# A change to a kernel

A Trainium2 kernel in raw Bass. Each change is traced through the code before it is run; then its result is given, and at the end why.

## The inputs

From the reference program:

~~~python
D_MODEL = 2048
BATCH = 1
SEQ = 256
DEPTH = 1
MLA_HEADS = 16
MLA_QK_DIM = 128
MLA_V_DIM = 128
MLA_Q_RANK = 512
MLA_KV_RANK = 256
IDX_HEADS = 16
IDX_DIM = 64
IDX_TOPK_MAX = 256
Q_BLOCK = 128
GLA_HEADS = 4
GLA_KEY_DIM = D_MODEL // 2
GLA_VAL_DIM = D_MODEL
GLA_GATE_RANK = 16
GLA_GATE_TAU = 16.0
GLA_CHUNK = 64
FFN_HIDDEN = -(-8 * D_MODEL // (3 * 256)) * 256
N_MIXERS = 2
DEEPNORM_ALPHA = (2 * DEPTH) ** 0.25
DEEPNORM_BETA = (8 * DEPTH) ** -0.25
NORM_EPS = 1e-5
kernel_name = "hybrid_dsa_gla_deepnorm"
_drawn_inputs = setup_inputs
def setup_inputs(seed: int = 0) -> dict:
    key = jax.random.key(seed)
    ks = iter(jax.random.split(key, 64))
    def nrm(shape, scale):
        return jax.random.normal(next(ks), shape, jnp.float32) * scale
    def gain(n):
        return 1.0 + nrm((n,), 0.02)
    D, F = D_MODEL, FFN_HIDDEN
    beta = DEEPNORM_BETA
    inp = {"x": nrm((BATCH, SEQ, D), 1.0)}
    inp["l0_w_in"] = nrm((D, MLA_Q_RANK + MLA_KV_RANK + IDX_DIM + IDX_HEADS), D ** -0.5)
    inp["l0_q_norm"] = gain(MLA_Q_RANK)
    inp["l0_kv_norm"] = gain(MLA_KV_RANK)
    inp["l0_w_uq"] = nrm((MLA_Q_RANK, MLA_HEADS * MLA_QK_DIM), MLA_Q_RANK ** -0.5)
    inp["l0_w_qidx"] = nrm((MLA_Q_RANK, IDX_HEADS * IDX_DIM), MLA_Q_RANK ** -0.5)
    inp["l0_w_uk"] = nrm((MLA_HEADS, MLA_QK_DIM, MLA_KV_RANK), MLA_KV_RANK ** -0.5)
    inp["l0_w_uv"] = nrm((MLA_HEADS, MLA_KV_RANK, MLA_V_DIM), MLA_KV_RANK ** -0.5)
    inp["l0_w_out"] = nrm((MLA_HEADS * MLA_V_DIM, D), beta * (MLA_HEADS * MLA_V_DIM) ** -0.5)
    inp["l0_ln1_g"] = gain(D)
    inp["l0_ln1_b"] = nrm((D,), 0.02)
    inp["l0_ffn_gate"] = nrm((D, F), D ** -0.5)
    inp["l0_ffn_up"] = nrm((D, F), D ** -0.5)
    inp["l0_ffn_down"] = nrm((F, D), beta * F ** -0.5)
    inp["l0_ln2_g"] = gain(D)
    inp["l0_ln2_b"] = nrm((D,), 0.02)
    inp["l1_w_in"] = nrm((D, 2 * GLA_KEY_DIM + 2 * GLA_VAL_DIM + GLA_GATE_RANK), D ** -0.5)
    inp["l1_w_gk_up"] = nrm((GLA_GATE_RANK, GLA_KEY_DIM), GLA_GATE_RANK ** -0.5)
    inp["l1_b_gk"] = nrm((GLA_KEY_DIM,), 0.1)
    inp["l1_head_norm"] = gain(GLA_VAL_DIM // GLA_HEADS)
    inp["l1_w_out"] = nrm((GLA_VAL_DIM, D), beta * GLA_VAL_DIM ** -0.5)
    inp["l1_ln1_g"] = gain(D)
    inp["l1_ln1_b"] = nrm((D,), 0.02)
    inp["l1_ffn_gate"] = nrm((D, F), D ** -0.5)
    inp["l1_ffn_up"] = nrm((D, F), D ** -0.5)
    inp["l1_ffn_down"] = nrm((F, D), beta * F ** -0.5)
    inp["l1_ln2_g"] = gain(D)
    inp["l1_ln2_b"] = nrm((D,), 0.02)
    return inp
def setup_inputs(seed=0):
    import zlib
    import numpy as np
    out = dict(_drawn_inputs(seed))
    spreads = {}
    factors = {'l0_q_norm': 5.219,
     'l0_kv_norm': 8.0,
     'l0_ln1_g': 2.674,
     'l0_ln1_b': 2.734,
     'l0_ln2_g': 2.791,
     'l0_ln2_b': 2.75}
    for name, (base, spread) in spreads.items():
        noise = np.random.default_rng([zlib.crc32(name.encode()), seed]).standard_normal(out[name].shape)
        drawn = base * np.exp(spread * noise) if base else spread * noise
        out[name] = __import__('jax').numpy.asarray(drawn.astype(out[name].dtype))
    for name, factor in factors.items():
        out[name] = (out[name] * factor).astype(out[name].dtype)
    return out
~~~

## The kernel

This version passes the check below. Parts that the changes do not touch are left out, as marked.

~~~python
from contextlib import ExitStack
import numpy as np
import concourse.bass as bass
from concourse import mybir
F32 = mybir.dt.float32
F32R = mybir.dt.float32r
ACT = mybir.ActivationFunctionType
ALU = mybir.AluOpType
AX = mybir.AxisListType
P = 128
D = 2048
S = 256
TOK = S // P
KD = D // P
Q_RANK = 512
KV_RANK = 256
IDX_DIM = 64
IDX_HEADS = 16
HEADS = 16
HD = 128
TOPK = min(256, S // 4)
FFN = 5632
KF = FFN // P
ALPHA = 2.0 ** 0.25
EPS = 1e-5
ATTN_SCALE = HD ** -0.5
IDX_SCALE = (IDX_HEADS ** -0.5) * (IDX_DIM ** -0.5)
W_IN = Q_RANK + KV_RANK + IDX_DIM + IDX_HEADS
KQ = Q_RANK // P
KV = KV_RANK // P
GH = 4
GROUPS = HEADS // GH
KEYS = S + P
MASKED = 1e30
NOT_CAUSAL = -3.0e38
TAKEN = -3.4e38
NOT_TAKEN = -3.2e38
RAW_ELEMS = 2048
HALF = RAW_ELEMS // 2
RING = 4
IN_COLS = S + W_IN
IN_SLOTS = 7
IN_RING = 3
IN_HELD = 6
IN_CUT = S + Q_RANK
TWO_PARTS = 4
IN_SPLITS = KD + TWO_PARTS
WARM = 5
TURN_AT = 2
TURN_OUT = (4, 5, 6, 7)
R_QIDX = IN_SPLITS // 2
R_GROUP = 12
R_OUT = R_GROUP + 2 * GROUPS
R_FFN = R_OUT + KD
R_DOWN = R_FFN + 2 * KF
POOL_NORM = HEADS - GH
EARLY = 6
TILE_AFTER = (6, 10)
PIECE_OF = {s: s + EARLY for s in range(4 * GROUPS - EARLY)}
MORE = range(2 * R_GROUP + 4, 2 * R_GROUP + 8)
SPLIT_OF = {s: 2 * R_GROUP + 10 + s for s in range(10)}
SPLIT_OF.update({13: 2 * R_OUT + 4, 15: 2 * R_OUT + 5, 17: 2 * R_OUT + 6, 18: 2 * R_OUT + 7})
RELU = 3
CHUNKS = D // 512
LAST_ORDER = (3, 0, 1, 2)
GC = 512
COL_GROUPS = D // GC
OUT_K = HALF // GC
OUT_HALVES = KD // OUT_K
DOWN_K = (2, 1) * 4 + (2, 2) * 8
DOWN_BLOCKS = len(DOWN_K) // 2
DOWN_K0 = tuple(sum(DOWN_K[:h]) for h in range(len(DOWN_K)))
HELD = len(DOWN_K) - 2 * RING
M_PIECE = (1, 1, 2, 2)
M_PER_GROUP = sum(M_PIECE)
M_GROUP = 4
M_OUT = M_GROUP + GROUPS * M_PER_GROUP
M_DOWN = M_OUT + COL_GROUPS
def first_bank(s):
    g, j = divmod(s, 4)
    return M_GROUP + M_PER_GROUP * g + sum(M_PIECE[:j])
FC = 2 * P
TILES = FFN // FC
TILE_HALVES = KD // 2
GU_EARLY = 5
T1_CHUNKS = (2, 3, 0, 1)
T1_HALVES = (4, 5, 6, 7, 0, 1, 2, 3)
USED_FFN = KD - 1 + (OUT_HALVES - 1) * COL_GROUPS
USED_DOWN = USED_FFN + 3 + (TILE_HALVES - 1) * (TILES - 1)
AFTER_IN = {R_QIDX: IN_SPLITS - 3, R_QIDX + 1: IN_SPLITS - 2, R_QIDX + 2: IN_SPLITS, R_QIDX + 3: IN_SPLITS}
def in_parts(k):
    if k < TWO_PARTS:
        return (2 * k, 0, IN_CUT), (2 * k + 1, IN_CUT, IN_COLS)
    return ((k + TWO_PARTS, 0, IN_COLS),)
def fills(r):
    return (r - R_QIDX) // RING + 1
def layer_kernel(nc, a):
    ctx = ExitStack()
    with ctx:
        def sb(name, shape, dt=F32):
            return ctx.enter_context(nc.sbuf_tensor(name, shape, dt))
        def sem(name):
            return ctx.enter_context(nc.semaphore(name))
# ... lines 104 to 107 left out
        act_t = sb("act_t", [P, KD, 2, S], F32R)
        base_r = nc.sbuf_base
        hid_t = sb("hid_t", [P, KF, 2, S], F32R)
        xn = sb("xn", [P, TOK, D])
        ident = sb("ident", [P, P])
        diag = sb("diag", [P, P])
        sig = sb("sig", [P, TOK, FC])
        hid = sb("hid", [P, TOK, FC])
        turned = sb("turned", [P, 2, S])
        stats = sb("stats", [P, TOK, COL_GROUPS * 6])
        small = sb("small", [P, 28])
        def at(base):
            offset = [base]
            def place(name, shape, dt=F32):
                t = nc.alloc_sbuf_tensor_at(name, shape, dt, offset=offset[0])
                offset[0] += int(np.prod(shape[1:])) * 4
                return t
            return place
        place = at(base_a)
# ... lines 127 to 146 left out
        down_hi = place("down_hi", [P, RING, HALF], F32R)
        down_lo = place("down_lo", [P, RING, HALF], F32R)
# ... lines 149 to 159 left out
        PROJ = Q_RANK + KV_RANK + 2 * IDX_DIM + IDX_HEADS
# ... lines 161 to 167 left out
        masked = place("masked", [P, P])
        rms_g = place("rms_g", [P, KQ + KV])
        ln1_rows = at(base_r + (KF * 2 * S - 2 * D) * 4)("ln1_rows", [P, 2, D])
        ln2_rows = at(base_a)("ln2_rows", [P, 2, D])
        ssq = small[:, 0:4]
        rms_v = small[:, 4:8]
        rstd4 = small[:, 8:12]
        rms_r = small[:, 24:28]
        mean_var = small[:, 12:16]
        ln_v = small[:, 16:18]
        ln_s = small[:, 18:20]
        ln_r = small[:, 20:22]
        table_in = sb("table_in", [P, 2])
        row_min = sb("row_min", [P, 2, TOK])
        row_sum = sb("row_sum", [P, 2, TOK])
        row_inv = sb("row_inv", [P, 2, TOK])
        acc = ctx.enter_context(nc.psum_tensor("acc", [P, 4, 512], F32))
        tp = ctx.enter_context(nc.psum_tensor("tp", [P, 4, 512], F32))
        raw_full = [sem(f"raw_full{i}") for i in range(RING)]
        in_first = sem("in_first")
        in_full = [sem(f"in_full{i}") for i in range(IN_SLOTS)]
        warm_set = sem("warm_set")
        table_set = sem("table_set")
# ... lines 191 to 194 left out
        out_done = sem("out_done")
# ... lines 196 to 204 left out
        proj_q0_done = sem("proj_q0_done")
        proj_q1_done = sem("proj_q1_done")
        proj_t = sem("proj_t")
        c_hi = sem("c_hi")
        c_lo = sem("c_lo")
        in_q_full = sem("in_q_full")
        in_kv_full = sem("in_kv_full")
        acc_full = sem("acc_full")
        acc_t0_full = sem("acc_t0_full")
        taken = sem("taken")
        logits_full = sem("logits_full")
        relu_done = sem("relu_done")
        score_step = sem("score_step")
        mask_set = sem("mask_set")
        mask_done = sem("mask_done")
        top_step = sem("top_step")
        bias_raw = sem("bias_raw")
        bias_done = sem("bias_done")
        qk_full = sem("qk_full")
# ... lines 224 to 227 left out
        prob_done = sem("prob_done")
        pt_full = sem("pt_full")
        pt_done = sem("pt_done")
        pv_full = sem("pv_full")
        o_hi = sem("o_hi")
        o_lo = sem("o_lo")
        res_done = sem("res_done")
        stat_done = sem("stat_done")
        aggr_done = sem("aggr_done")
        var_done = sem("var_done")
        sqrt_done = sem("sqrt_done")
        diag_done = sem("diag_done")
        shift_full = sem("shift_full")
        y_gained = sem("y_gained")
        rstd_done = sem("rstd_done")
        x1_scaled = sem("x1_scaled")
        x1_done = sem("x1_done")
        xt_full = sem("xt_full")
        xt_hi = sem("xt_hi")
# ... lines 247 to 255 left out
        y_done = sem("y_done")
# ... lines 257 to 260 left out
        def flat(name):
            return a[name].rearrange("n p e -> (n p) e")
        w_out_rows, w_gu_rows, w_down_rows = flat("w_out"), flat("w_gu"), flat("w_down")
        def used_out(g, h):
            n = OUT_HALVES - 1
            return (pe_used, KD - 1 + n * g + h + 1) if h < n else (acc_full, M_OUT + g + 1)
        def used_ffn(i, h):
            n = TILE_HALVES - 1
            return (pe_used, USED_FFN + 3 + n * (i - 1) + h + 1) if h < n else (ffn_full, i + 1)
        def hid_of(i, x):
            tile = hid_flat[:, bass.ds(i * 4 * S, 4 * S)].rearrange("p (c x s) -> p c x s", c=2, x=2)
            return tile[:, :, x, :]
        def used_down(g, h):
            n = len(DOWN_K) - 1
            return (pe_used, USED_DOWN + n * g + h + 1) if h < n else (acc_full, M_DOWN + g + 1)
        def split_place(v):
            return (more_hi, more_lo) if v in MORE else (w_hi, w_lo)
        def before_split(v):
            if v < 2 * R_QIDX + RING or v in MORE:
                return None
            return used_static(v - RING if v - RING not in MORE else v - 2 * RING)
        values = (v_a[:, 0, :, :], v_a[:, 1, :, :], v_b)
        def used_static(v):
            if v < 2 * R_GROUP:
                return acc_full, v - 2 * R_QIDX + 1
            if v < 2 * R_OUT:
                return acc_full, first_bank(v - 2 * R_GROUP + 1)
            return used_out(*divmod(v - 2 * R_OUT, OUT_HALVES))
        @block.sync
        def _(sp):
            def load(r, slot, dst_elems, src):
                sp.wait_ge(lo_done, AFTER_IN.get(r, 2 * r - 6) if isinstance(r, int) else 2 * r - 6)
                sp.dma_start(raw[:, slot, 0:dst_elems], src).then_inc(raw_full[slot], 16)
            sp.dma_start(raw_in[:, 0, 0:IN_CUT], a["x_w"][0][:, 0:IN_CUT]).then_inc(in_first, 16)
            sp.dma_start(raw_in[:, 0, IN_CUT:IN_COLS], a["x_w"][0][:, IN_CUT:IN_COLS]).then_inc(in_full[0], 16)
            for k in range(1, KD):
                if k >= IN_SLOTS:
                    sp.wait_ge(lo_done, in_parts(k - IN_SLOTS)[-1][0] + 1)
                sp.dma_start(raw_in[:, k % IN_SLOTS, :], a["x_w"][k]).then_inc(in_full[k % IN_SLOTS], 16)
            def rows(dst, first, full):
                for n in range(2):
                    row = a["ln_rows"][first + n:first + n + 1, :].broadcast_to([P, D])
                    sp.dma_start(dst[:, n, :], row).then_inc(full, 16)
            for n in range(2):
                load(R_QIDX + n, (R_QIDX + n) % RING, RAW_ELEMS, a["w_qidx"][n])
            for g in range(GROUPS):
                r = R_GROUP + 2 * g
                load(r, r % RING, RAW_ELEMS, a["w_uq"][g])
                load(r + 1, (r + 1) % RING, RAW_ELEMS, a["w_ukv"][g])
                if g == 0:
                    sp.dma_start(xn[:], a["x"].rearrange("(t p) d -> p t d", p=P)).then_inc(xn_full, 16)
            with sp.Fori(0, COL_GROUPS) as g:
                for j in range(RING):
                    load(R_OUT + RING * g + j, j, RAW_ELEMS,
                         w_out_rows[bass.ds(g * P, P), j * RAW_ELEMS:(j + 1) * RAW_ELEMS])
            sp.wait_ge(pv_full, HEADS)
            rows(ln1_rows, 0, ln1_rows_full)
            with sp.Fori(0, TILES) as i:
                for j in range(RING):
                    load(R_FFN + RING * i + j, j, RAW_ELEMS,
                         w_gu_rows[bass.ds(i * P, P), j * RAW_ELEMS:(j + 1) * RAW_ELEMS])
            def load_down(g, b):
                k0, k1 = DOWN_K0[2 * b], DOWN_K0[2 * b] + DOWN_K[2 * b] + DOWN_K[2 * b + 1]
                load(R_DOWN + DOWN_BLOCKS * g + b, b % RING, (k1 - k0) * GC,
                     w_down_rows[bass.ds(g * P, P), k0 * GC:k1 * GC])
            for b in range(RING):
                load_down(0, b)
            sp.wait_ge(ffn_full, TILES)
            rows(ln2_rows, 2, ln2_rows_full)
            for b in range(RING, DOWN_BLOCKS):
                load_down(0, b)
            with sp.Fori(1, COL_GROUPS) as g:
                for b in range(DOWN_BLOCKS):
                    load_down(g, b)
            def store(t, c):
                sp.dma_start(a["out"][t * P:(t + 1) * P, c * 512:(c + 1) * 512],
                             xn[:, t, c * 512:(c + 1) * 512]).then_inc(out_done, 16)
            for t in range(TOK):
                for n, c in enumerate(range(CHUNKS) if t == 0 else LAST_ORDER):
                    sp.wait_ge(y_done, CHUNKS * t + n + 1)
                    store(t, c)
            sp.wait_ge(out_done, 16 * 8)
        @block.scalar
        def _(act):
            def load_table(func):
                act.activation(table_in[:, 1:2], table_in[:, 0:1], func)
            act.wait_ge(table_set, 1)
            load_table(ACT.Sqrt)
            def hi_in(k):
                slot = k % IN_SLOTS
                for v, c0, c1 in in_parts(k):
# ... lines 352 to 359 left out
                    else:
                        dst = held_hi[:, k - KD + IN_HELD, c0:c1]
                    act.activation(dst, raw_in[:, slot, c0:c1], ACT.Copy).then_inc(hi_done, 1)
            def hi_static(v):
                r, half = divmod(v, 2)
                if half == 0:
                    act.wait_ge(raw_full[r % RING], 16 * fills(r))
                if before_split(v) is not None:
                    act.wait_ge(*before_split(v))
                act.activation(split_place(v)[0][:, v % RING, :], raw[:, r % RING, half * HALF:(half + 1) * HALF],
                               ACT.Copy).then_inc(hi_done, 1)
            def take(m, dst):
                act.wait_ge(acc_full, m + 1)
                src = acc[:, m % 4, :]
                if len(dst.shape) == 3:
                    src = src.rearrange("p (n s) -> p n s", s=S)
                act.activation(dst, src, ACT.Copy).then_inc(taken, 1)
            def take_qidx(m):
                take(m, qidx_t[:, 2 * m:2 * m + 2, :])
            def take_piece(s):
                g, j = divmod(s, 4)
                m = first_bank(s)
                if j < 2:
                    take(m, q_t[:, g % 2, 2 * j:2 * j + 2, :])
                elif j == 2:
                    for n in range(2):
                        take(m + n, k_t[:, g % 2, 2 * n:2 * n + 2, :])
                else:
                    for t in range(TOK):
                        take(m + t, values[g % 3][:, t, :])
# ... lines 390 to 393 left out
            def square(n, src, width):
                if n > 0:
                    act.wait_ge(ssq_done, n)
                act.activation(sq[:, 0:width], src, ACT.Square,
                               accum_out=ssq[:, n:n + 1]).then_inc(ssq_done, 1)
            c_kv, c_idx = Q_RANK, Q_RANK + KV_RANK
            c_end = c_idx + 2 * IDX_DIM + IDX_HEADS
            def take_kv(t):
                act.wait_ge(in_kv_full, t + 1)
                act.activation(proj[:, t, c_kv:c_idx + IDX_DIM], acc[:, 2 * t + 1, 0:KV_RANK + IDX_DIM],
                               ACT.Copy).then_inc(proj_done, 1)
                act.activation(proj[:, t, c_idx + IDX_DIM:c_end], acc[:, 2 * t + 1, KV_RANK:W_IN - Q_RANK],
                               ACT.Copy).then_inc(proj_done, 1)
                act.wait_ge(proj_done, 2 * t + 1)
                square(TOK + t, proj[:, t, c_kv:c_idx], KV_RANK)
# ... lines 409 to 418 left out
            def c_hi_step(n):
                act.wait_ge(proj_t, n + 1)
                dst = cq_t[:, n, 0, :] if n < KQ else ckv_t[:, n - KQ, 0, :]
                act.activation(dst, tp[:, n % 4, (n // 4) * S:(n // 4 + 1) * S], ACT.Copy,
                               scale=rms_g[:, n:n + 1]).then_inc(c_hi, 1)
# ... lines 424 to 461 left out
            for s in range(HEADS + 4):
# ... lines 463 to 465 left out
                if 3 <= s < HEADS + 3:
                    act.wait_ge(pt_full, s - 2)
                    act.activation(prob_t[:, (s - 3) % 2, :], tp[:, 2, 0:KEYS], ACT.Copy).then_inc(pt_done, 1)
                if s < HEADS:
                    for t in range(TOK):
# ... lines 471 to 477 left out
                if s in SPLIT_OF:
                    hi_static(SPLIT_OF[s])
            def hi_loop(used, raw_count, half, slot, n=HALF, first=None):
                first = half * n if first is None else first
                if half == 0:
                    act.wait_ge(raw_full[slot], 16 * raw_count)
                act.wait_ge(*used)
                act.activation(w_hi[:, (2 * slot + half) % RING, 0:n], raw[:, slot, first:first + n],
                               ACT.Copy).then_inc(hi_done, 1)
            def out_half(h, g):
                hi_loop(used_out(g, h - 4) if h >= 4 else used_out(g - 1, h + 4), fills(R_OUT + h // 2) + g,
                        h % 2, h // 2)
            with act.Fori(1, COL_GROUPS - 1) as g:
                for h in range(OUT_HALVES):
                    out_half(h, g)
            def hi_static_to(dst, used, r, half):
                if half == 0:
                    act.wait_ge(raw_full[r % RING], 16 * fills(r))
                if used is not None:
                    act.wait_ge(*used)
                act.activation(dst, raw[:, r % RING, half * HALF:(half + 1) * HALF], ACT.Copy).then_inc(hi_done, 1)
            for h in range(OUT_HALVES):
                r = R_OUT + RING * (COL_GROUPS - 1) + h // 2
                if h < RING:
                    hi_static_to(out_hi[:, h, :], None, r, h % 2)
                else:
                    hi_static_to(w_hi[:, h - RING, :], used_out(COL_GROUPS - 2, h), r, h % 2)
            for j in range(GU_EARLY):
                hi_static_to(gu_hi[:, j, :], None, R_FFN + j // 2, j % 2)
            def sqrt_step(t, n):
                act.wait_ge(var_done, n)
                act.activation(ln_s[:, t:t + 1], ln_v[:, t:t + 1], ACT.Sqrt).then_inc(sqrt_done, 1)
            def turned_hi(t, n):
                c = T1_CHUNKS[n] if t == 1 else n
                act.wait_ge(xt_full, CHUNKS * t + n + 1)
                src = tp[:, c, :].rearrange("p (k s) -> p k s", s=P)
                act.activation(act_t[:, 4 * c:4 * c + 4, 0, t * P:(t + 1) * P], src, ACT.Copy).then_inc(xt_hi, 1)
            def late_hi(h):
                hi_static_to(w_hi[:, h % RING, :], used_out(COL_GROUPS - 1, h), R_FFN + h // 2, h % 2)
            load_table(ACT.Sqrt)
            sqrt_step(0, 1)
            turned_hi(0, 0)
            turned_hi(0, 1)
            turned_hi(0, 2)
            late_hi(5)
            turned_hi(0, 3)
            late_hi(6)
            late_hi(7)
            sqrt_step(1, 2)
            for n in range(CHUNKS):
                turned_hi(1, n)
            def silu_step(i, c):
                act.wait_ge(ffn_full, i + 1)
                act.activation(sig[:], acc[:, 2 * c:2 * c + 2, 0:FC], ACT.Silu).then_inc(ffn_sig, 1)
            def hid_hi(i):
                act.wait_ge(ffn_turned, i + 1)
                act.activation(hid_of(i, 0), turned[:], ACT.Copy).then_inc(ffn_hi, 1)
            def ffn_tile(i, c):
                for h in range(TILE_HALVES):
                    used = used_ffn(i - 1, h + RING) if h < RING else used_ffn(i, h - RING)
                    hi_loop(used, fills(R_FFN + h // 2) + i, h % 2, h // 2)
                    if h == 3:
                        silu_step(i - 1, 1 - c)
                    if h == 6:
                        hid_hi(i - 1)
            ffn_tile(1, 1)
            with act.Fori(1, TILES // 2) as i:
                ffn_tile(2 * i, 0)
                ffn_tile(2 * i + 1, 1)
            def down_half(h, g):
                n = len(DOWN_K)
                used = used_down(g, h - 4) if h >= 4 else \
                    used_ffn(TILES - 1, h + 4) if isinstance(g, int) and g == 0 else used_down(g - 1, h + n - 4)
                hi_loop(used, fills(R_DOWN + h // 2) + DOWN_BLOCKS // RING * g, h % 2, h // 2 % RING,
                        n=DOWN_K[h] * GC, first=h % 2 * HALF)
# ... lines 553 to 574 left out
        def _(dve):
            dve.memset(sig[:], 0.0).then_inc(warm_set, 1)
            def lo_in(k):
                for v, c0, c1 in in_parts(k):
                    dve.wait_ge(hi_done, v + 1)
                    if k < KD - IN_HELD:
                        hi_, lo_ = in_hi[:, k % IN_RING, c0:c1], in_lo[:, k % IN_RING, c0:c1]
                    else:
                        n = k - KD + IN_HELD
                        hi_, lo_ = held_hi[:, n, c0:c1], held_lo[:, n, c0:c1]
                    dve.tensor_tensor(lo_, raw_in[:, k % IN_SLOTS, c0:c1], hi_, ALU.subtract).then_inc(lo_done, 1)
            def lo_static(v):
                r, half = divmod(v, 2)
                dve.wait_ge(hi_done, v + 1)
                dve.tensor_tensor(w_lo[:, v % RING, :], raw[:, r % RING, half * HALF:(half + 1) * HALF],
                                  w_hi[:, v % RING, :], ALU.subtract).then_inc(lo_done, 1)
# ... lines 591 to 610 left out
            def c_lo_step(n):
                dve.wait_ge(c_hi, n + 1)
                hi_, lo_ = (cq_t[:, n, 0, :], cq_t[:, n, 1, :]) if n < KQ else \
                    (ckv_t[:, n - KQ, 0, :], ckv_t[:, n - KQ, 1, :])
                dve.scalar_tensor_tensor(out=lo_, in0=tp[:, n % 4, (n // 4) * S:(n // 4 + 1) * S],
                                         scalar=rms_g[:, n:n + 1], in1=hi_, op0=ALU.mult,
                                         op1=ALU.subtract).then_inc(c_lo, 1)
# ... lines 618 to 662 left out
            for s in range(HEADS + 4):
# ... lines 664 to 691 left out
                if POOL_NORM < s <= HEADS:
                    dve.wait_ge(inv_done, s)
                    dve.wait_ge(prob_done, 2 * (s - 1))
                    for t, cols in blocks:
                        dve.tensor_scalar(prob[:, (s - 1) % 3, cols], prob[:, (s - 1) % 3, cols],
                                          row_inv[:, s % 2, t:t + 1], None, ALU.mult).then_inc(prob_done, 1)
            def lo_loop(v, half, slot, n=HALF, first=None):
                first = half * n if first is None else first
                dve.wait_ge(hi_done, v + 1)
                h = (2 * slot + half) % RING
                dve.tensor_tensor(w_lo[:, h, 0:n], raw[:, slot, first:first + n], w_hi[:, h, 0:n],
                                  ALU.subtract).then_inc(lo_done, 1)
            def residual(g, t, m0, n0):
                part = xn[:, t, g * GC:(g + 1) * GC]
                if t == 0:
                    dve.wait_ge(acc_t0_full, m0 - M_OUT + g + 1)
                else:
                    dve.wait_ge(acc_full, m0 + g + 1)
                dve.scalar_tensor_tensor(out=part, in0=part, scalar=ALPHA, in1=acc[:, 2 * (g % 2) + t, :],
                                         op0=ALU.mult, op1=ALU.add).then_inc(res_done, 1)
                dve.wait_ge(res_done, n0 + TOK * g + t + 1)
                dve.bn_stats(stats[:, t, 6 * g:6 * g + 6], part).then_inc(stat_done, 1)
            def lo_to(dst, src_hi, v, slot, half, n=HALF):
                dve.wait_ge(hi_done, v + 1)
                dve.tensor_tensor(dst, raw[:, slot, half * HALF:half * HALF + n], src_hi,
                                  ALU.subtract).then_inc(lo_done, 1)
# ... lines 718 to 726 left out
                        residual(g - 1, h // 2 - 2, M_OUT, 0)
                    elif 0 < g < COL_GROUPS - 1 and h in (2, 4):
                        residual(g - 1, h // 2 - 1, M_OUT, 0)
            dve.wait_ge(out_begun, 1)
            dve.scalar_tensor_tensor(out=acc[:, 3, :], in0=xn[:, 1, 3 * GC:4 * GC], scalar=ALPHA, in1=acc[:, 3, :],
                                     op0=ALU.mult, op1=ALU.add).then_inc(res_done, 1)
            for j in range(GU_EARLY):
                lo_to(gu_lo[:, j, :], gu_hi[:, j, :], 2 * R_FFN + j, j // 2, j % 2)
            def row_var(t, n):
                dve.wait_ge(stat_done, TOK * COL_GROUPS * ((n + 1) // 2) - 1 + t)
                dve.bn_aggr(mean_var[:, 2 * t:2 * t + 2], stats[:, t, :]).then_inc(aggr_done, 1)
                dve.wait_ge(aggr_done, n)
                dve.tensor_scalar(ln_v[:, t:t + 1], mean_var[:, 2 * t + 1:2 * t + 2], EPS, None, ALU.add)\
                   .then_inc(var_done, 1)
            def row_rstd(t, n):
                dve.wait_ge(sqrt_done, n)
                dve.reciprocal(ln_r[:, t:t + 1], ln_s[:, t:t + 1]).then_inc(rstd_done, 1)
                dve.wait_ge(rstd_done, n)
            def row_stats(t, n):
                row_var(t, n)
                row_rstd(t, n)
            def centre(t, c, rows_, scaled):
                part = xn[:, t, c * 512:(c + 1) * 512]
                src = acc[:, 3, :] if (t, c) == (1, 3) else part
                dve.scalar_tensor_tensor(out=part, in0=src, scalar=mean_var[:, 2 * t:2 * t + 1],
                                         in1=rows_[:, 0, c * 512:(c + 1) * 512], op0=ALU.subtract,
                                         op1=ALU.mult).then_inc(scaled, 1)
            def shift(t, c, rows_, scaled, done, n=None):
                part = xn[:, t, c * 512:(c + 1) * 512]
                dve.wait_ge(scaled, CHUNKS * t + (c if n is None else n) + 1)
                dve.scalar_tensor_tensor(out=part, in0=part, scalar=ln_r[:, t:t + 1],
                                         in1=rows_[:, 1, c * 512:(c + 1) * 512], op0=ALU.mult,
                                         op1=ALU.add).then_inc(done, 1)
            def normalize(t, rows_, scaled, done):
                for c in range(CHUNKS):
                    centre(t, c, rows_, scaled)
                    if c > 0:
                        shift(t, c - 1, rows_, scaled, done)
                shift(t, CHUNKS - 1, rows_, scaled, done)
            def turned_lo(t, n):
                c = T1_CHUNKS[n] if t == 1 else n
                dve.wait_ge(xt_hi, CHUNKS * t + n + 1)
                dve.tensor_tensor(act_t[:, 4 * c:4 * c + 4, 1, t * P:(t + 1) * P],
                                  tp[:, c, :].rearrange("p (k s) -> p k s", s=P),
                                  act_t[:, 4 * c:4 * c + 4, 0, t * P:(t + 1) * P], ALU.subtract).then_inc(xt_lo, 1)
            def late_lo(h):
                lo_loop(2 * R_FFN + h, h % 2, h // 2)
            def last_residual(n_acc, n_res):
                part = xn[:, 0, 3 * GC:4 * GC]
                dve.wait_ge(acc_t0_full, n_acc)
                dve.scalar_tensor_tensor(out=part, in0=part, scalar=ALPHA, in1=acc[:, 2, :], op0=ALU.mult,
                                         op1=ALU.add).then_inc(res_done, 1)
                dve.wait_ge(res_done, n_res)
                dve.bn_stats(stats[:, 0, 18:24], part).then_inc(stat_done, 1)
            last_residual(COL_GROUPS, TOK * COL_GROUPS)
            row_stats(0, 1)
# ... lines 783 to 788 left out
            def centre_1(n):
                centre(1, T1_CHUNKS[n], ln1_rows, x1_scaled)
            def shift_1(n):
                shift(1, T1_CHUNKS[n], ln1_rows, x1_scaled, x1_done, n)
# ... lines 793 to 809 left out
            def gate_up(i, c):
                dve.wait_ge(ffn_sig, i + 1)
                dve.tensor_tensor(hid[:], sig[:], acc[:, 2 * c:2 * c + 2, FC:2 * FC], ALU.mult).then_inc(ffn_hid, 1)
            def turn_hid(i, to):
                if to[0] == 0:
                    dve.wait_ge(ffn_hid, i + 1)
                for b in to:
                    for n in range(4):
                        src = hid[32 * n:32 * n + 32, :, :].rearrange("p t (c f) -> p t c f", c=2)
                        dst = turned[32 * b:32 * b + 32, :, :].rearrange("p c (t s) -> p t c s", t=TOK)
                        last = dve.transpose(dst[:, :, :, 32 * n:32 * n + 32], src[:, :, :, 32 * b:32 * b + 32])
                if to[-1] == 3:
                    last.then_inc(ffn_turned, 1)
            def hid_lo(i):
                dve.wait_ge(ffn_hi, i + 1)
                dve.tensor_tensor(hid_of(i, 1), turned[:], hid_of(i, 0), ALU.subtract).then_inc(ffn_lo, 1)
            def ffn_tile(i, c):
                for h in range(TILE_HALVES):
                    lo_loop(2 * R_FFN + TILE_HALVES * i + h, h % 2, h // 2)
                    if h == 3:
                        gate_up(i - 1, 1 - c)
                        turn_hid(i - 1, (0, 1))
                    if h == 4:
                        turn_hid(i - 1, (2, 3))
                    if h == 6:
                        hid_lo(i - 1)
# ... lines 836 to 857 left out
            dve.scalar_tensor_tensor(out=acc[:, 3, :], in0=xn[:, 1, 3 * GC:4 * GC], scalar=ALPHA, in1=acc[:, 3, :],
                                     op0=ALU.mult, op1=ALU.add).then_inc(res_done, 1)
            dve.wait_ge(ln2_rows_full, 32)
            for c in range(CHUNKS - 1):
                part = xn[:, 1, c * 512:(c + 1) * 512]
                dve.tensor_tensor(part, part, ln2_rows[:, 0, c * 512:(c + 1) * 512], ALU.mult).then_inc(y_gained, 1)
            last_residual(M_DOWN - M_OUT + COL_GROUPS, 2 * TOK * COL_GROUPS)
            row_stats(0, 3)
            normalize(0, ln2_rows, y_scaled, y_done)
            dve.wait_ge(acc_full, M_DOWN + COL_GROUPS)
            dve.bn_stats(stats[:, 1, 18:24], acc[:, 3, :]).then_inc(stat_done, 1)
            row_stats(1, 4)
            dve.scalar_tensor_tensor(out=ln_s[:, 0:1], in0=mean_var[:, 2:3], scalar=-1.0, in1=ln_r[:, 1:2],
                                     op0=ALU.mult, op1=ALU.mult).then_inc(rstd_done, 1)
            dve.wait_ge(rstd_done, 5)
            dve.tensor_scalar(diag[:], ident[:], ln_s[:, 0:1], None, ALU.mult).then_inc(diag_done, 1)
            part = xn[:, 1, 3 * GC:4 * GC]
            dve.scalar_tensor_tensor(out=part, in0=acc[:, 3, :], scalar=mean_var[:, 2:3],
                                     in1=ln2_rows[:, 0, 3 * GC:4 * GC], op0=ALU.subtract,
                                     op1=ALU.mult).then_inc(y_scaled, 1)
            dve.wait_ge(y_scaled, CHUNKS + 1)
            dve.scalar_tensor_tensor(out=part, in0=part, scalar=ln_r[:, 1:2], in1=ln2_rows[:, 1, 3 * GC:4 * GC],
                                     op0=ALU.mult, op1=ALU.add).then_inc(y_done, 1)
            for c in range(CHUNKS - 1):
                part = xn[:, 1, c * 512:(c + 1) * 512]
                dve.wait_ge(shift_full, c + 1)
                dve.scalar_tensor_tensor(out=part, in0=part, scalar=ln_r[:, 1:2], in1=tp[:, c, :], op0=ALU.mult,
                                         op1=ALU.add).then_inc(y_done, 1)
        @block.gpsimd
        def _(pool):
            pool.memset(table_in[:], 1.0).then_inc(table_set, 1)
            pool.memset(ident[:], 0.0).then_inc(ident_done, 1)
            pool.wait_ge(ident_done, 1)
            pool.affine_select(out=ident[:], in_=ident[:], compare_op=ALU.not_equal, fill=1.0, base=0,
                               pattern=[[-1, P]], channel_multiplier=1).then_inc(ident_done, 1)
            pool.wait_ge(hi_done, IN_SPLITS - IN_HELD)
            pool.dma_start(rms_g[:], a["rms_g_t"]).then_inc(rms_full, 16)
            blocks = ((0, slice(0, P), P), (1, slice(P, KEYS), S))
            pool.memset(not_causal[:], 0.0).then_inc(mask_set, 1)
            pool.memset(masked[:], 0.0).then_inc(mask_set, 1)
            pool.wait_ge(mask_set, 2)
            for t, cols, n in blocks:
                half_set = pool.affine_select(out=not_causal[:, cols], in_=not_causal[:, cols],
                                              compare_op=ALU.is_ge, fill=NOT_CAUSAL, base=t * P,
                                              pattern=[[-1, n]], channel_multiplier=1)
            half_set.then_inc(mask_done, 1)
            pool.affine_select(out=masked[:], in_=masked[:], compare_op=ALU.is_ge, fill=MASKED, base=0,
                               pattern=[[-1, P]], channel_multiplier=1).then_inc(mask_done, 1)
            def lo_pool(v):
                pool.wait_ge(hi_done, v + 1)
                pool.wait_ge(lo_done, v)
                w = v % RING
                pool.tensor_tensor(more_lo[:, w, :], raw[:, v // 2 % RING, v % 2 * HALF:(v % 2 + 1) * HALF],
                                   more_hi[:, w, :], ALU.subtract).then_inc(lo_done, 1)
            pool.wait_ge(score_step, 2 * IDX_HEADS)
            for v in MORE:
                lo_pool(v)
            for s in range(POOL_NORM):
                pool.wait_ge(inv_done, s + 1)
                for t, cols, n in blocks:
                    pool.tensor_scalar(prob[:, s % 3, cols], prob[:, s % 3, cols],
                                       row_inv[:, (s + 1) % 2, t:t + 1], None, ALU.mult).then_inc(prob_done, 1)
        @block.tensor
        def _(pe):
# ... lines 922 to 924 left out
            def in_product(k, t, b):
                c0, c1 = ((S, IN_CUT), (IN_CUT, IN_COLS))[b]
                tok = slice(t * P, (t + 1) * P)
                if k < KD - IN_HELD:
                    hi_, lo_ = in_hi[:, k % IN_RING, :], in_lo[:, k % IN_RING, :]
                else:
                    hi_, lo_ = held_hi[:, k - KD + IN_HELD, :], held_lo[:, k - KD + IN_HELD, :]
                for x, w in ((hi_, hi_), (hi_, lo_), (lo_, hi_)):
                    last = pe.matmul(acc[:, 2 * t + b, 0:c1 - c0], x[:, tok], w[:, c0:c1],
                                     start=(k == 0 and x is hi_ and w is hi_), stop=(k == KD - 1 and x is lo_))
                return last
            def in_wait(k, part):
                parts = in_parts(k)
                if part < len(parts):
                    pe.wait_ge(lo_done, parts[part][0] + 1)
# ... lines 940 to 957 left out
            def turn(t, tiles):
                for n in tiles:
                    last = pe.transpose(tp[:, n % 4, (n // 4) * S + t * P:(n // 4) * S + (t + 1) * P],
                                        proj[:, t, n * P:(n + 1) * P], ident[:])
                    if t == TOK - 1:
                        last.then_inc(proj_t, 1)
# ... lines 964 to 1039 left out
            def product(bank0, t, lhs, k, parts, w, n, start, stop, resumed=False):
                for x, part in ((0, parts[0]), (0, parts[1]), (1, parts[0])):
                    last = pe.matmul(acc[:, bank0 + t, :], lhs[:, k, x, t * P:(t + 1) * P],
                                     part[:, w, n * GC:(n + 1) * GC],
                                     start=(start and x == 0 and part is parts[0]), stop=(stop and x == 1),
                                     skip_group_check=resumed)
                return last
            def wide(bank0, lhs, w, k_n, stop):
                def of(t, k, n):
                    return product(bank0, t, lhs, k, (w_hi, w_lo), w, n, k == 0, stop and (k, n) == k_n[-1])
# ... lines 1050 to 1115 left out
            def turn_in(t, n):
                c = T1_CHUNKS[n] if t == 1 else n
                pe.wait_ge(x1_done, CHUNKS * t + n + 1)
                if t == 1:
                    pe.wait_ge(xt_lo, c + 1)
                for b in range(4):
                    k = 4 * c + b
                    last = pe.transpose(tp[:, c, b * P:(b + 1) * P], xn[:, t, k * P:(k + 1) * P], ident[:])
                last.then_inc(xt_full, 1)
# ... lines 1125 to 1127 left out
                def half_of(t, h):
                    parts = (out_hi, out_lo) if h < RING else (w_hi, w_lo)
                    for n in range(OUT_K):
                        k = OUT_K * h + n
                        paused = t == 1 and h == 0 and n == OUT_K - 1
                        last = product(2 * (g % 2), t, o_t, k, parts, h % RING, n, k == 0, k == KD - 1 or paused,
                                       t == 1 and h > 0)
                    return last
# ... lines 1136 to 1151 left out
            def gu_half(bank, t, h, products=every, first=None, last=None):
                early = first is not None and h < GU_EARLY
                parts, w = ((gu_hi, gu_lo), h) if early else ((w_hi, w_lo), h % RING)
                for n in range(2):
                    k = 2 * h + n
                    for x, part in products:
                        done = pe.matmul(acc[:, bank, :], act_t[:, k, x, t * P:(t + 1) * P],
                                         parts[part][:, w, n * GC:(n + 1) * GC],
                                         start=((h, n, x, part) == (first, 0, 0, 0)),
                                         stop=((h, n, x, part) == (last, 1) + products[-1]))
                return done
            def first_tile():
# ... lines 1164 to 1178 left out
                for n, h in enumerate(T1_HALVES):
                    if n % 2 == 0:
                        pe.wait_ge(xt_lo, CHUNKS + n // 2 + 1)
                    last = gu_half(1, 1, h, first=T1_HALVES[0], last=T1_HALVES[-1])
                    if n < 3:
# ... lines 1184 to 1187 left out
            def ffn_tile(i, c):
                if not (isinstance(i, int) and i == 1):
                    pe.wait_ge(ffn_hid, i - 1)
                for h in range(TILE_HALVES):
                    pe.wait_ge(lo_done, 2 * R_FFN + TILE_HALVES * i + h + 1)
                    for n in range(2):
                        for t in range(TOK):
                            last = product(2 * c, t, act_t, 2 * h + n, (w_hi, w_lo), h % RING, n,
                                           (h, n) == (0, 0), (h, n) == (TILE_HALVES - 1, 1))
                    last.then_inc(*((pe_used, 1) if h < TILE_HALVES - 1 else (ffn_full, 1)))
            first_tile()
            ffn_tile(1, 1)
            with pe.Fori(1, TILES // 2) as i:
                ffn_tile(2 * i, 0)
                ffn_tile(2 * i + 1, 1)
            def down_half(g, h, tokens):
                parts = (down_hi, down_lo) if g == COL_GROUPS - 1 and h >= HELD + RING else (w_hi, w_lo)
                for n in range(DOWN_K[h]):
                    k = DOWN_K0[h] + n
                    for t in tokens:
                        paused = g == COL_GROUPS - 1 and t == 1 and h == HELD - 1 and n == DOWN_K[h] - 1
                        last = product(2 * (g % 2), t, hid_t, k, parts, h % RING, n, k == 0,
                                       k == KF - 1 or paused, g == COL_GROUPS - 1 and t == 1 and h >= HELD)
                return last
            def down_group(g):
                both = range(TOK)
                pe.wait_ge(res_done, TOK * (COL_GROUPS - 1 + g))
                pe.wait_ge(ffn_hid, TILES - 1 + g % 2)
                held = HELD if g == COL_GROUPS - 1 else len(DOWN_K) - 1
                for h in range(held):
                    pe.wait_ge(lo_done, 2 * R_DOWN + len(DOWN_K) * g + h + 1)
                    if g == 0 and h == 0:
                        pe.wait_ge(ffn_lo, TILES - 1)
                    down_half(g, h, both).then_inc(pe_used, 1)
                for t in both:
                    if g == COL_GROUPS - 1 and t == 1:
                        pe.wait_ge(res_done, 2 * TOK * COL_GROUPS - 1)
                    for h in range(held, len(DOWN_K)):
                        if t == 0:
                            pe.wait_ge(lo_done, 2 * R_DOWN + len(DOWN_K) * g + h + 1)
                        if g == 0:
                            pe.wait_ge(ffn_lo, TILES)
                        last = down_half(g, h, (t,))
                    last.then_inc(*((acc_t0_full, 1) if t == 0 else (acc_full, 1)))
            for g in range(COL_GROUPS):
                down_group(g)
            pe.wait_ge(ln2_rows_full, 32)
            for c in range(CHUNKS - 1):
                pe.matmul(tp[:, c, :], ident[:], ln2_rows[:, 1, c * 512:(c + 1) * 512], start=True, stop=False)
            pe.wait_ge(diag_done, 1)
            for c in range(CHUNKS - 1):
                pe.matmul(tp[:, c, :], diag[:], ln2_rows[:, 0, c * 512:(c + 1) * 512], start=False,
                          stop=True).then_inc(shift_full, 1)
_OUT = ((1, S, D), "float32")
def kernel(**inputs):
    from concourse import bacc
    from concourse.bass_utils import run_bass_kernel_spmd
    w = {n: np.asarray(v) for n, v in inputs.items()}
    def k_tiles(m, cols):
        k, n = m.shape
        return m.reshape(k // P, P, n // cols, cols).transpose(2, 1, 0, 3).reshape(n // cols, P, -1)
# ... lines 1249 to 1267 left out
    for name, value in arrays.items():
        value = np.ascontiguousarray(value)
        feed["in_" + name] = value
        aps[name] = nc.dram_tensor("in_" + name, value.shape, mybir.dt.from_np(value.dtype),
                                   kind="ExternalInput").ap()
    aps["out"] = nc.dram_tensor("out_0", (S, D), F32, kind="ExternalOutput").ap()
# ... lines 1274 to 1277 left out
~~~

## The check

Each version is built for the chip and then run in the instruction-level simulator with its race detector on. The run must end, and the outputs must be finite and agree with the reference within bounds. A version can fail by a data race, a semaphore race, a deadlock, NaN or inf, wrong values, a read of memory that it has not written, or a refusal by the build. The simulator fills memory that was never written with NaN and refuses most reads of bytes that still belong to an earlier tile. The race detector takes semaphore waits and drains, with what follows from them, as order. Queue order serves between TensorE's matmuls and transposes, except in the row-tile case below; on another engine it does not order a compute instruction's write after an earlier compute instruction's read, whatever the distance. It also counts as data races, when nothing orders them, two engines on one PSUM bank and 32-partition quadrant, reads included; two matmuls from different row tiles of one tiling mode into one bank and quadrant; and two Pool instructions in which different Q7 cores both read or both write the same 16 partitions, the cores being counted from each operand's start partition. A wait on an engine's compute instruction covers its earlier compute instructions. Most reads of SBUF or PSUM bytes last written under another tensor's name are refused, padding included.

## Change 1, to the kernel above

~~~diff
--- before.py
+++ after.py
@@ -62,7 +62,7 @@
 SPLIT_OF.update({13: 2 * R_OUT + 4, 15: 2 * R_OUT + 5, 17: 2 * R_OUT + 6, 18: 2 * R_OUT + 7})
 RELU = 3
 CHUNKS = D // 512
-LAST_ORDER = (3, 0, 1, 2)
+LAST_PARTS = ((0, 0, 512), (1, 0, 512), (2, 0, 256), (2, 256, 512))
 GC = 512
 COL_GROUPS = D // GC
 OUT_K = HALF // GC
@@ -114,7 +114,7 @@
         sig = sb("sig", [P, TOK, FC])
         hid = sb("hid", [P, TOK, FC])
         turned = sb("turned", [P, 2, S])
-        stats = sb("stats", [P, TOK, COL_GROUPS * 6])
+        stats = sb("stats", [P, TOK, (COL_GROUPS + 1) * 6])
         small = sb("small", [P, 28])
         def at(base):
             offset = [base]
@@ -174,10 +174,10 @@
         rstd4 = small[:, 8:12]
         rms_r = small[:, 24:28]
         mean_var = small[:, 12:16]
-        ln_v = small[:, 16:18]
         ln_s = small[:, 18:20]
         ln_r = small[:, 20:22]
         table_in = sb("table_in", [P, 2])
+        eps = sb("eps", [P, 1])
         row_min = sb("row_min", [P, 2, TOK])
         row_sum = sb("row_sum", [P, 2, TOK])
         row_inv = sb("row_inv", [P, 2, TOK])
@@ -211,6 +211,7 @@
         in_kv_full = sem("in_kv_full")
         acc_full = sem("acc_full")
         acc_t0_full = sem("acc_t0_full")
+        half_full = sem("half_full")
         taken = sem("taken")
         logits_full = sem("logits_full")
         relu_done = sem("relu_done")
@@ -234,7 +235,7 @@
         res_done = sem("res_done")
         stat_done = sem("stat_done")
         aggr_done = sem("aggr_done")
-        var_done = sem("var_done")
+        eps_set = sem("eps_set")
         sqrt_done = sem("sqrt_done")
         diag_done = sem("diag_done")
         shift_full = sem("shift_full")
@@ -332,14 +333,16 @@
             with sp.Fori(1, COL_GROUPS) as g:
                 for b in range(DOWN_BLOCKS):
                     load_down(g, b)
-            def store(t, c):
-                sp.dma_start(a["out"][t * P:(t + 1) * P, c * 512:(c + 1) * 512],
-                             xn[:, t, c * 512:(c + 1) * 512]).then_inc(out_done, 16)
-            for t in range(TOK):
-                for n, c in enumerate(range(CHUNKS) if t == 0 else LAST_ORDER):
-                    sp.wait_ge(y_done, CHUNKS * t + n + 1)
-                    store(t, c)
-            sp.wait_ge(out_done, 16 * 8)
+            def store(n, t, c, c0=0, c1=512):
+                sp.wait_ge(y_done, n)
+                sp.dma_start(a["out"][t * P:(t + 1) * P, c * 512 + c0:c * 512 + c1],
+                             xn[:, t, c * 512 + c0:c * 512 + c1]).then_inc(out_done, 16)
+            for c in range(CHUNKS):
+                store(c + 1, 0, c)
+            store(CHUNKS + 1, 1, CHUNKS - 1)
+            for n, (c, c0, c1) in enumerate(LAST_PARTS):
+                store(CHUNKS + 2 + n, 1, c, c0, c1)
+            sp.wait_ge(out_done, 16 * (CHUNKS + 1 + len(LAST_PARTS)))
         @block.scalar
         def _(act):
             def load_table(func):
@@ -505,8 +508,9 @@
             for j in range(GU_EARLY):
                 hi_static_to(gu_hi[:, j, :], None, R_FFN + j // 2, j % 2)
             def sqrt_step(t, n):
-                act.wait_ge(var_done, n)
-                act.activation(ln_s[:, t:t + 1], ln_v[:, t:t + 1], ACT.Sqrt).then_inc(sqrt_done, 1)
+                act.wait_ge(aggr_done, n)
+                act.activation(ln_s[:, t:t + 1], mean_var[:, 2 * t + 1:2 * t + 2], ACT.Sqrt,
+                               bias=eps[:]).then_inc(sqrt_done, 1)
             def turned_hi(t, n):
                 c = T1_CHUNKS[n] if t == 1 else n
                 act.wait_ge(xt_full, CHUNKS * t + n + 1)
@@ -514,6 +518,7 @@
                 act.activation(act_t[:, 4 * c:4 * c + 4, 0, t * P:(t + 1) * P], src, ACT.Copy).then_inc(xt_hi, 1)
             def late_hi(h):
                 hi_static_to(w_hi[:, h % RING, :], used_out(COL_GROUPS - 1, h), R_FFN + h // 2, h % 2)
+            act.wait_ge(eps_set, 1)
             load_table(ACT.Sqrt)
             sqrt_step(0, 1)
             turned_hi(0, 0)
@@ -733,11 +738,8 @@
             for j in range(GU_EARLY):
                 lo_to(gu_lo[:, j, :], gu_hi[:, j, :], 2 * R_FFN + j, j // 2, j % 2)
             def row_var(t, n):
-                dve.wait_ge(stat_done, TOK * COL_GROUPS * ((n + 1) // 2) - 1 + t)
-                dve.bn_aggr(mean_var[:, 2 * t:2 * t + 2], stats[:, t, :]).then_inc(aggr_done, 1)
-                dve.wait_ge(aggr_done, n)
-                dve.tensor_scalar(ln_v[:, t:t + 1], mean_var[:, 2 * t + 1:2 * t + 2], EPS, None, ALU.add)\
-                   .then_inc(var_done, 1)
+                dve.wait_ge(stat_done, TOK * COL_GROUPS * ((n + 1) // 2) - 1 + t + n // 4)
+                dve.bn_aggr(mean_var[:, 2 * t:2 * t + 2], stats[:, t, 0:6 * (COL_GROUPS + n // 4)]).then_inc(aggr_done, 1)
             def row_rstd(t, n):
                 dve.wait_ge(sqrt_done, n)
                 dve.reciprocal(ln_r[:, t:t + 1], ln_s[:, t:t + 1]).then_inc(rstd_done, 1)
@@ -864,8 +866,10 @@
             last_residual(M_DOWN - M_OUT + COL_GROUPS, 2 * TOK * COL_GROUPS)
             row_stats(0, 3)
             normalize(0, ln2_rows, y_scaled, y_done)
+            dve.wait_ge(half_full, 1)
+            dve.bn_stats(stats[:, 1, 18:24], acc[:, 3, 0:S]).then_inc(stat_done, 1)
             dve.wait_ge(acc_full, M_DOWN + COL_GROUPS)
-            dve.bn_stats(stats[:, 1, 18:24], acc[:, 3, :]).then_inc(stat_done, 1)
+            dve.bn_stats(stats[:, 1, 24:30], acc[:, 3, S:2 * S]).then_inc(stat_done, 1)
             row_stats(1, 4)
             dve.scalar_tensor_tensor(out=ln_s[:, 0:1], in0=mean_var[:, 2:3], scalar=-1.0, in1=ln_r[:, 1:2],
                                      op0=ALU.mult, op1=ALU.mult).then_inc(rstd_done, 1)
@@ -878,14 +882,15 @@
             dve.wait_ge(y_scaled, CHUNKS + 1)
             dve.scalar_tensor_tensor(out=part, in0=part, scalar=ln_r[:, 1:2], in1=ln2_rows[:, 1, 3 * GC:4 * GC],
                                      op0=ALU.mult, op1=ALU.add).then_inc(y_done, 1)
-            for c in range(CHUNKS - 1):
-                part = xn[:, 1, c * 512:(c + 1) * 512]
+            for c, c0, c1 in LAST_PARTS:
+                part = xn[:, 1, c * 512 + c0:c * 512 + c1]
                 dve.wait_ge(shift_full, c + 1)
-                dve.scalar_tensor_tensor(out=part, in0=part, scalar=ln_r[:, 1:2], in1=tp[:, c, :], op0=ALU.mult,
+                dve.scalar_tensor_tensor(out=part, in0=part, scalar=ln_r[:, 1:2], in1=tp[:, c, c0:c1], op0=ALU.mult,
                                          op1=ALU.add).then_inc(y_done, 1)
         @block.gpsimd
         def _(pool):
             pool.memset(table_in[:], 1.0).then_inc(table_set, 1)
+            pool.memset(eps[:], EPS).then_inc(eps_set, 1)
             pool.memset(ident[:], 0.0).then_inc(ident_done, 1)
             pool.wait_ge(ident_done, 1)
             pool.affine_select(out=ident[:], in_=ident[:], compare_op=ALU.not_equal, fill=1.0, base=0,
@@ -1209,6 +1214,18 @@
                         last = product(2 * (g % 2), t, hid_t, k, parts, h % RING, n, k == 0,
                                        k == KF - 1 or paused, g == COL_GROUPS - 1 and t == 1 and h >= HELD)
                 return last
+            def down_end(h):
+                for half in range(2):
+                    cols = slice(half * S, half * S + S)
+                    for n in range(DOWN_K[h]):
+                        k = DOWN_K0[h] + n
+                        for x, part in ((0, down_hi), (0, down_lo), (1, down_hi)):
+                            last = pe.matmul(acc[:, 3, cols], hid_t[:, k, x, P:2 * P],
+                                             part[:, h % RING, n * GC + half * S:n * GC + half * S + S],
+                                             start=False, stop=(k == KF - 1 and x == 1), skip_group_check=True)
+                    if half == 0:
+                        last.then_inc(half_full, 1)
+                return last
             def down_group(g):
                 both = range(TOK)
                 pe.wait_ge(res_done, TOK * (COL_GROUPS - 1 + g))
@@ -1227,7 +1244,10 @@
                             pe.wait_ge(lo_done, 2 * R_DOWN + len(DOWN_K) * g + h + 1)
                         if g == 0:
                             pe.wait_ge(ffn_lo, TILES)
-                        last = down_half(g, h, (t,))
+                        if (g, t, h) == (COL_GROUPS - 1, 1, len(DOWN_K) - 1):
+                            last = down_end(h)
+                        else:
+                            last = down_half(g, h, (t,))
                     last.then_inc(*((acc_t0_full, 1) if t == 0 else (acc_full, 1)))
             for g in range(COL_GROUPS):
                 down_group(g)
~~~

### Trace

1. The hunks, in order.
- `LAST_ORDER` becomes `LAST_PARTS`, four column parts of the second token tile.
- `stats` grows from 24 to 30 elements per token tile.
- `ln_v` goes, and `eps` [P, 1] arrives.
- Semaphore `half_full` is added, and `var_done` gives way to `eps_set`.
- The SP stores use explicit `y_done` counts and a new `out_done` total.
- `sqrt_step` waits on `aggr_done` and reads `mean_var` with `bias=eps[:]`; ACT waits on `eps_set` before `load_table(ACT.Sqrt)`.
- `row_var` loses its add of EPS and takes `n // 4` into its count and width.
- DVE takes the final `bn_stats` of `acc[:, 3, :]` in two halves.
- The final shift loop runs over `LAST_PARTS`.
- Pool sets `eps`.
- PE gains `down_end`, called once for the last h of the last group, t == 1.

2. Stores. Token tile 0 gives `y_done` 1 to 4. The chunk-3 shift of tile 1 gives 5, and the four parts give 6, 7, 8, 9. The stores wait for 1..4, then `CHUNKS + 1` = 5, then `CHUNKS + 2 + n` = 6..9. The parts are (0, 0..512), (1, 0..512), (2, 0..256), (2, 256..512), which with chunk 3 cover all 2048 columns. There are 4 + 1 + 4 = 9 DMAs, and the last wait is 16 * 9 = 144. The wait is met exactly when all have landed.

3. `eps`. Is it written before ACT reads it? Pool runs `pool.memset(eps[:], EPS).then_inc(eps_set, 1)`, and ACT runs `act.wait_ge(eps_set, 1)` ahead of `sqrt_step(0, 1)`. Nothing printed writes `eps` again. The Trainium skill, on ScalarE, says a bias may be a [128, 1] per-partition pointer operand, so [P, 1] in SBUF is legal. The order holds.

4. `mean_var` as input of ACT. `bn_aggr` increments `aggr_done`, and `act.wait_ge(aggr_done, n)` precedes the Sqrt. For n = 1 the column read is 1; for n = 4 (t = 1) it is 3. Could a later `bn_aggr` overwrite a column that ACT is still reading? `bn_aggr` n = 3 rewrites columns 0:2, and DVE has passed `dve.wait_ge(sqrt_done, n)` for n = 1 in `row_rstd`. For n = 4 over n = 2, the call of `row_rstd` for tile 1 lies in left-out lines; in the final section `row_stats(0, 3)` waits for `sqrt_done` 3, which ACT's third increment can only follow the second, and a wait on an engine's compute instruction covers its earlier compute instructions. This closes. The dropped `dve.wait_ge(aggr_done, n)` also ordered `mean_var` for DVE's `centre`; in the final section `row_rstd` waits on `sqrt_done`, which follows `aggr_done`, so that order survives.

5. `stat_done` counts. n = 1: 8 * 1 - 1 + 0 + 0 = 7. n = 2, t = 1: 8. n = 3: 8 * 2 - 1 = 15. n = 4, t = 1: 16 - 1 + 1 + 1 = 17. The increments are 8 for the first norm and, for the second, 7 before the halves and 2 from them, 17 in all. The n = 4 wait is met after both halves. Its slice is 0:30, written as 0:18 by the groups and 18:24 and 24:30 by the two halves. Earlier calls use 0:24, so 24:30 is not read before it is written. Whether `bn_aggr` weighs the 256-wide records against 512-wide ones, the Trainium skill does not say.

6. `down_end`, by numbers. `DOWN_K` has 24 entries summing to 44, `HELD` = 16, and h = 23 has `DOWN_K[23]` = 2 and `DOWN_K0[23]` = 42, so k = 42, 43. Slot is 23 % 4 = 3, with `down_hi` and `down_lo` because 23 >= 20, as in `down_half`. Right-operand columns are n * 512 + half * 256, with end at most 512 + 256 + 256 = 1024 = HALF. The stationary slice P:2P is t = 1. `2 * (g % 2) + t` with g = 3 gives bank 3, matching `acc[:, 3, cols]`. Per half there are 2 * 3 = 6 matmuls, `start=False`, accumulating onto the bits left set. Arithmetic is unchanged, and the wait on `lo_done` for h = 23 was made during t = 0.

7. `half_full` and what follows it. The sixth matmul of half 0 increments it. PE then issues six matmuls of half 1, writing `acc[:, 3, 256:512]`, with no wait between them. DVE, after `normalize(0, ...)`, runs `dve.wait_ge(half_full, 1)` and `dve.bn_stats(stats[:, 1, 18:24], acc[:, 3, 0:S])`. Does that share a bank with the running matmuls? `acc` is [P, 4, 512] F32: one index is 512 * 4 = 2048 bytes, one whole bank. Columns 0:256 and 256:512 are the two 1 KiB halves of bank 3. Both accesses span 128 partitions, so all four quadrants are shared.

8. Is there anything that orders the half-1 matmuls against that read? DVE's next wait, `dve.wait_ge(acc_full, M_DOWN + COL_GROUPS)`, stands after the first `bn_stats`. PE in half 1 waits for nothing from DVE. DVE may arrive late because of `normalize`, but no semaphore makes it so. Disjoint columns do not help: the Trainium skill's PSUM page says TensorE writing and VectorE reading one bank and quadrant at once raises `PSUM_COLLISION`, disjoint columns included, and that PSUM must be guarded by bank and quadrant. The removed form waited for `acc_full` before any read of the bank. The suspicion stands: six matmuls and one `bn_stats` on bank 3, unordered.

9. Remaining places. The second `bn_stats`, 256:512, follows the full `acc_full` count and is ordered after both halves. The part loop reads `tp[:, c, c0:c1]` after `shift_full` c + 1; the bank is complete, but for c = 0 PE may be writing bank 1 of `tp`, a different bank. Both parts of chunk 2 wait for 3. No race there.

10. Weighing. Counts, shapes, operands and first writes agree, and no circular wait appears, since `half_full` comes from PE without need of anything that DVE does after its wait for it. The one fault is in step 8, and it exists on every schedule as a missing order, in a check that counts two engines on one PSUM bank and quadrant as a data race. The forecast is a race on bank 3 of `acc`, between the half-1 matmuls of `down_end` and the `bn_stats` of the first half.

Verdict before the run: it fails with a data race (chance of passing: 4 in 100).

### Result

The version failed with a data race.

~~~text
PsumBankConflict: PSUM bank conflict (core 0): DVE READ(acc) and the earlier PE WRITE(acc) both use PSUM bank 3, partitions 0-31, and nothing orders them: the earlier instruction is PE instruction #4393 and engine DVE is only synchronized with PE instructions through #4387.
Prior Instruction I-5658 :  PE Matmult out=[dt.float32@acc_set+1792:[[2048, 128], [1, 256]]] in=[dt.float32r@down_hi_64_set+3840:[[4096, 128], [1, 256]], dt.float32r@hid_t_set+22400:[[22528, 128], [1, 128]]] start_tensor_calc=False stop_tensor_calc=True tile_size=(128, 128) tile_position=(0, 0)  update:S[acc_full]++1
Current Instruction I-2408 : DVE BNStats wait:S[half_full]>=1 out=[dt.float32@stats_set+48:[[60, 128], [1, 6]]] in=[dt.float32@acc_set+1536:[[2048, 128], [1, 256]]]  update:S[stat_done]++1
~~~

## Trying a fix

Step 8 found it: I-5658 (#4393) is the last half-1 matmul of `down_end`, I-2408 the first-half `bn_stats`, synchronized only through #4387. A repair can put the halves in separate banks; bank 1, drained after group 2 with its written-bits set, can take the resumed second half.

~~~diff
--- before.py
+++ after.py
@@ -858,6 +858,12 @@
                         residual(g - 1, h // 2 - 1, M_DOWN, TOK * COL_GROUPS)
             dve.wait_ge(*used_down(COL_GROUPS - 1, HELD - 1))
-            dve.scalar_tensor_tensor(out=acc[:, 3, :], in0=xn[:, 1, 3 * GC:4 * GC], scalar=ALPHA, in1=acc[:, 3, :],
-                                     op0=ALU.mult, op1=ALU.add).then_inc(res_done, 1)
+            dve.wait_ge(res_done, 2 * TOK * COL_GROUPS - 2)
+            for half in range(2):
+                cols = slice(half * S, half * S + S)
+                seeded = dve.scalar_tensor_tensor(out=acc[:, 3 - 2 * half, cols],
+                                                  in0=xn[:, 1, 3 * GC + half * S:3 * GC + half * S + S],
+                                                  scalar=ALPHA, in1=acc[:, 3, cols],
+                                                  op0=ALU.mult, op1=ALU.add)
+            seeded.then_inc(res_done, 1)
             dve.wait_ge(ln2_rows_full, 32)
             for c in range(CHUNKS - 1):
@@ -870,5 +876,5 @@
             dve.bn_stats(stats[:, 1, 18:24], acc[:, 3, 0:S]).then_inc(stat_done, 1)
             dve.wait_ge(acc_full, M_DOWN + COL_GROUPS)
-            dve.bn_stats(stats[:, 1, 24:30], acc[:, 3, S:2 * S]).then_inc(stat_done, 1)
+            dve.bn_stats(stats[:, 1, 24:30], acc[:, 1, S:2 * S]).then_inc(stat_done, 1)
             row_stats(1, 4)
             dve.scalar_tensor_tensor(out=ln_s[:, 0:1], in0=mean_var[:, 2:3], scalar=-1.0, in1=ln_r[:, 1:2],
@@ -877,7 +883,11 @@
             dve.tensor_scalar(diag[:], ident[:], ln_s[:, 0:1], None, ALU.mult).then_inc(diag_done, 1)
             part = xn[:, 1, 3 * GC:4 * GC]
-            dve.scalar_tensor_tensor(out=part, in0=acc[:, 3, :], scalar=mean_var[:, 2:3],
-                                     in1=ln2_rows[:, 0, 3 * GC:4 * GC], op0=ALU.subtract,
-                                     op1=ALU.mult).then_inc(y_scaled, 1)
+            for half in range(2):
+                cols = slice(half * S, half * S + S)
+                c0 = 3 * GC + half * S
+                centred = dve.scalar_tensor_tensor(out=xn[:, 1, c0:c0 + S], in0=acc[:, 3 - 2 * half, cols],
+                                                   scalar=mean_var[:, 2:3], in1=ln2_rows[:, 0, c0:c0 + S],
+                                                   op0=ALU.subtract, op1=ALU.mult)
+            centred.then_inc(y_scaled, 1)
             dve.wait_ge(y_scaled, CHUNKS + 1)
             dve.scalar_tensor_tensor(out=part, in0=part, scalar=ln_r[:, 1:2], in1=ln2_rows[:, 1, 3 * GC:4 * GC],
@@ -1216,13 +1226,14 @@
                 return last
             def down_end(h):
+                hi_, lo_ = (down_hi, down_lo) if h >= HELD + RING else (w_hi, w_lo)
                 for half in range(2):
                     cols = slice(half * S, half * S + S)
                     for n in range(DOWN_K[h]):
                         k = DOWN_K0[h] + n
-                        for x, part in ((0, down_hi), (0, down_lo), (1, down_hi)):
-                            last = pe.matmul(acc[:, 3, cols], hid_t[:, k, x, P:2 * P],
+                        for x, part in ((0, hi_), (0, lo_), (1, hi_)):
+                            last = pe.matmul(acc[:, 3 - 2 * half, cols], hid_t[:, k, x, P:2 * P],
                                              part[:, h % RING, n * GC + half * S:n * GC + half * S + S],
                                              start=False, stop=(k == KF - 1 and x == 1), skip_group_check=True)
-                    if half == 0:
+                    if half == 0 and h == len(DOWN_K) - 1:
                         last.then_inc(half_full, 1)
                 return last
@@ -1245,5 +1256,5 @@
                         if g == 0:
                             pe.wait_ge(ffn_lo, TILES)
-                        if (g, t, h) == (COL_GROUPS - 1, 1, len(DOWN_K) - 1):
+                        if g == COL_GROUPS - 1 and t == 1:
                             last = down_end(h)
                         else:
~~~

After `half_full`, PE writes only bank 1 while DVE reads bank 3. `res_done` 14 orders the bank-1 seed after group 2's residual, and 15 orders the resumed matmuls after both seeds; bits set by group 2 make those in bank 1 accumulate. Counts stay. The risks are left-out lines that change `res_done` or use bank 1, and whether `bn_aggr` weighs the 256-wide records correctly, which the race had hidden. Passing seems likely. Chance of passing: 82 in 100.

The patched version passed the check.

The run confirms the cure in the simulator; the patched version was not run on a chip. The overlap stays, with the resumed blocks split into column halves. The forecast's "PE writes only bank 1" is false: after the six matmuls PE goes on to `tp` banks 0 to 2. The wait for `res_done` 14 was met; that it covers the group 2 residual rests on left-out lines. No printed place needs the same mend.

## Why change 1 failed

The rule is in the stated check and in the Trainium skill's PSUM page: two engines on one bank and quadrant must be ordered, disjoint columns included. Before the change, the final `bn_stats` of bank 3 stood behind `dve.wait_ge(acc_full, M_DOWN + COL_GROUPS)`, which the last matmul of the group meets.

A chip would be exposed too. Where the accesses overlap, the PSUM page reports `PSUM_COLLISION` and mostly wrong data for the reader. Whether `normalize` would delay DVE past the six matmuls is not run.

The trace in hindsight. Steps 7 and 8 decided it: one bank, six unordered matmuls and a read released by `half_full`.

Step 8 is false in "waited for `acc_full` before any read of the bank". The residual `scalar_tensor_tensor` with `in1=acc[:, 3, :]` reads bank 3 before that wait; PE's wait for `res_done` 2 × 2 × 4 − 1 = 15 holds back its later writes. Behind that `acc_full` wait stood the final `bn_stats` and the later `scalar_tensor_tensor` with `in0=acc[:, 3, :]`.

Step 4 rested partly on left-out lines for tile 1. The `eps` and `LAST_PARTS` edits stay in the patched version, and the check found no fault in them. The weighting of 256-wide records, left open in step 5, is still in use there: the outputs agree with the reference within bounds, which is as far as the run settles it.

To carry over. When part of a matmul output is released so that VectorE or ScalarE can start early, check whether later matmuls still write the same 2 KiB PSUM bank and quadrant. If they do, the read must wait for the last of those writes, not only for the last write to its own columns; or the later matmuls must wait for the read, as PE's wait for `res_done` 15 does here; or the parts must be accumulated in different banks or quadrants.
